# A change to a kernel

A Trainium2 kernel in raw Bass. Each change is traced through the code before it is run; then its result is given, and at the end why.

## The inputs

From the reference program:

~~~python
D_MODEL = 2048
BATCH = 1
SEQ = 256
DEPTH = 2
D_MIX = D_MODEL
HEAD_DIM = 128
N_HEADS_A = 8
N_HEADS_B = 8
D_A = N_HEADS_A * HEAD_DIM
D_B = N_HEADS_B * HEAD_DIM
IDX_HEADS = 16
IDX_DIM = 64
TOPK_MAX = 256
Q_BLOCK = 128
RET_CHUNK = 128
N_BUCKETS = 32
MAX_EXACT = 16
MAX_DISTANCE = 128
ROPE_BASE = 10000.0
EPS = 1e-6
IN_SIZES = (D_A, HEAD_DIM, HEAD_DIM, D_A, IDX_HEADS * IDX_DIM, IDX_DIM, IDX_HEADS, D_B, D_B, D_B, D_B)
N_IN = 2 * D_A + 2 * HEAD_DIM + IDX_HEADS * IDX_DIM + IDX_DIM + IDX_HEADS + 4 * D_B
DEPTH_2 = 1
PLE_DIM = 256
D_CONV = D_MODEL // 2
CONV_K = 3
D_REC = D_MODEL // 2
HG_HEAD_DIM = 128
HG_HEADS = D_REC // HG_HEAD_DIM
HG_VDIM = D_REC // HG_HEADS
CHUNK = 64
LB_FLOOR = 1e-30
IN_SPLITS = [D_CONV, D_CONV, D_CONV, D_CONV,
             D_REC, D_REC, D_REC, D_REC,
             D_MODEL, D_MODEL]
IN_COLS = sum(IN_SPLITS)
_drawn_inputs = setup_inputs
def setup_inputs(seed=0):
    out = dict(first_inputs(seed))
    for name, value in second_inputs(seed + 1).items():
        if name != "x":
            out[name + "_2"] = value
    return out
def setup_inputs(seed=0):
    import zlib
    import numpy as np
    out = dict(_drawn_inputs(seed))
    spreads = {}
    factors = {'q_norm_gain': 8.0,
     'k_norm_gain': 8.0,
     'ret_norm_gain': 4.968,
     'norm_mix_g_2': 4.236,
     'hg_norm_g_2': 64.0,
     'ple_norm_g_2': 64.0,
     'final_norm_g_2': 7.743,
     'p_2': 8.0,
     'w_ple_gate_2': 8.0,
     'w_ple_proj_2': 8.0}
    for name, (base, spread) in spreads.items():
        noise = np.random.default_rng([zlib.crc32(name.encode()), seed]).standard_normal(out[name].shape)
        drawn = base * np.exp(spread * noise) if base else spread * noise
        out[name] = __import__('jax').numpy.asarray(drawn.astype(out[name].dtype))
    for name, factor in factors.items():
        out[name] = (out[name] * factor).astype(out[name].dtype)
    return out
~~~

## The kernel

This version passes the check below. Parts that the changes do not touch are left out, as marked.

~~~python
from contextlib import ExitStack, contextmanager
import math
import numpy as np
import concourse.bass as bass
from concourse import mybir
F32 = mybir.dt.float32
F32R = mybir.dt.float32r
I32 = mybir.dt.int32
U8 = mybir.dt.uint8
ALU = mybir.AluOpType
ACT = mybir.ActivationFunctionType
AX = mybir.AxisListType.X
ds = bass.ds
P = 128
D = 2048
S = 256
M = S // P
KT = D // P
DEPTH = 2
HD = 128
NH = 8
# ... lines 22 to 24 left out
NB = 32
# ... lines 26 to 28 left out
CH = 512
# ... lines 30 to 44 left out
C_ID = 0
C_MASK = C_ID + P
C_INV = C_MASK + 2 * P
C_QG = C_INV + HD // 2
# ... lines 49 to 56 left out
for _n, _k in (("c", 16), ("norm_mix_g_2", 16), ("hg_norm_g_2", 8), ("ple_norm_g_2", 16), ("conv_w_2", 24),
               ("lb_param_2", 8), ("ret_norm_gain", 16), ("q_norm_gain", 2), ("k_norm_gain", 2)):
    V2[_n] = (_at, _k)
# ... lines 60 to 68 stand in the diff
    k[:, C_ID:C_ID + P] = np.eye(P)
    r = np.arange(P)
# ... lines 71 to 90 left out
class Seen:
    def __init__(self, eng, sem, start=0):
        self.eng, self.sem, self.n, self.i, self.per, self.base = eng, sem, start, None, 0, 0
    def next(self, more=1):
        self.n += more
        return self.n + self.base if self.i is None else self.i * self.per + (self.base + self.n)
    def skip(self, n):
        self.n += n
    def ahead(self, n):
        v = self.next(n)
        self.n -= n
        return v
@contextmanager
def loop(eng, turns, per):
    with eng.Fori(0, turns) as i:
        for s, n in per.items():
            s.i, s.per, s.base, s.n = i, n, s.n, 0
        yield i
        for s, n in per.items():
            assert s.n == n, (s.sem, s.n, n)
            s.i, s.n, s.base = None, s.base + turns * n, 0
def bc(ap, n):
    return ap.unsqueeze(len(ap.shape)).broadcast_to([*ap.shape, n])
def build(nc, x, c, positions, rel_bias, norm_gain, w_mod, b_mod, w_in, q_norm_gain, k_norm_gain, ret_norm_gain,
# ... lines 115 to 117 left out
    with ctx:
# ... lines 119 to 123 left out
        ht_hi = sb("ht_hi", [P, KT, S], F32R)
        ht_lo = sb("ht_lo", [P, KT, S], F32R)
        proj = sb("proj", [P, M, 8192])
# ... lines 127 to 133 left out
        modc = sb("modc", [P, DEPTH * 48])
        acol = sb("acol", [P, DEPTH * KT])
        lbc = sb("lbc", [P, 3 * NH])
        cs = proj[:, 1, N_IN + 384:N_IN + 640].rearrange("p (a m d) -> p a m d", a=2, m=M)
        xn = sb("xn", [P, 2, M, P])
# ... lines 139 to 144 left out
        ident = kst[:, C_ID:C_ID + P]
# ... lines 146 to 157 left out
        pcol_i = proj[:, 1, 2560:2562].bitcast(I32)
        pcol = proj[:, 1, 2562:2564]
# ... lines 160 to 165 stand in the diff
            return vcol[:, P + V2[n][0] + i:P + V2[n][0] + i + k]
        bias = scr[:, 0:3072].rearrange("p (h k) -> p h k", h=NH)
# ... lines 168 to 172 left out
        ttmp2 = scr[:, 5632:6144].rearrange("p (b t) -> p b t", b=2)
# ... lines 174 to 193 left out
        def level_views(dst, src):
            for n in range(LEVELS):
                h = 64 >> n
# ... lines 197 to 202 stand in the diff
        gates = nc.dram_tensor("gates", (DEPTH * KT, P), F32, kind="Internal").ap()
# ... lines 204 to 211 left out
        raw_landed = [sem(f"raw_landed{j}") for j in range(RAW)]
# ... lines 213 to 224 left out
        gate_out = sem("gate_out")
        gate_bc = sem("gate_bc")
# ... lines 227 to 233 left out
        turn_in = sem("turn_in")
        turned = sem("turned")
        turn_hi = sem("turn_hi")
        turn_lo = sem("turn_lo")
# ... lines 238 to 303 left out
        p_landed = sem("p_landed")
        fin_g = sem("fin_g")
# ... lines 306 to 321 left out
        REC, GATES, CONV = 4096, 8192, 0
# ... lines 323 to 325 left out
        def _(sp):
# ... lines 327 to 385 left out
            sp.dma_start(out_rows, proj[:, :, 0:D]).then_inc(s_out, 16)
            sp.wait_ge(s_out, 16)
        @block.tensor
        def _(pe):
            pe.sem_inc(split_used, SPL)
            pe.sem_inc(turned, 2)
# ... lines 392 to 395 left out
            pe.sem_inc(cv_turned, 2)
# ... lines 397 to 406 stand in the diff
                        for u, kt in enumerate(kts):
                            for m in range(M):
                                hi_m, lo_m = (a[:, kt, m * P:(m + 1) * P] for a in (ht_hi, ht_lo))
                                start, stop = x % group == 0 and u == 0, x % group == group - 1 and u == len(kts) - 1
                                o = acc[:, buf, m, 0:width]
                                pe.matmul(o, hi_m, w_hi[:, slot, u, 0:width], start=start, stop=False)
                                pe.matmul(o, hi_m, w_lo[:, slot, u, 0:width], start=False, stop=False)
                                mm = pe.matmul(o, lo_m, w_hi[:, slot, u, 0:width], start=False, stop=stop)
                        mm.then_inc(split_used, 1)
                        if x // 8 < mods and x % 8 == 7:
                            pe.wait_ge(raw_read, lo.next(2))
                            mod_sums(x // 8 % 2)
                        elif x // 8 < mods and x % 2:
                            lo.skip(2)
                        if side:
                            side(t, x, first)
                if drain:
                    pe.wait_ge(acc_taken, taken.ahead(2))
                per = {taken: len(halves) // group, lo: len(halves) + 8 * mods}
                if mods:
# ... lines 427 to 435 stand in the diff
                        body(i, False)
            def chunk_halves(n):
                return [(h % SPL, (2 * h, 2 * h + 1)) for h in range(8)] * n
            def turn(n):
                with loop(pe, n, {t_in: 2, t_lo: 2}):
                    for b in range(2):
                        pe.wait_ge(turn_in, t_in.next())
                        pe.wait_ge(turn_lo, t_lo.next())
                        for m in range(M):
                            tr = pe.transpose(tps[:, b, m * P:(m + 1) * P], xn[:, b, m, :], ident)
                        tr.then_inc(turned, 1)
# ... lines 447 to 449 left out
            pe.transpose(tps[:, 0, P:P + NV2], xn[0:NV2, 0, 0, :], ident[0:NV2, 0:NV2]).then_inc(vec_turned, 1)
# ... lines 451 to 505 left out
            def heads(t, x, first):
# ... lines 507 to 509 left out
                for b in range(2):
# ... lines 511 to 521 left out
                    if x % 8 == 5:
                        pe.wait_ge(probs_ready, prb.next())
                        for n in range(3):
                            tr = pe.transpose(tps[:, b, n * P:(n + 1) * P], lg[:, b, n * P:(n + 1) * P], ident)
                        tr.then_inc(probs_turned, 1)
# ... lines 527 to 533 left out
            def retention():
                with loop(pe, 4, {rd: 2, rq: 2, rs: 2, rt: 2}) as i:
                    for b in range(2):
                        pe.wait_ge(rot_done, rd.next())
                        for w in range(2):
                            for m in range(M):
                                tr = pe.transpose(tps[:, b, w * S + m * P:w * S + (m + 1) * P], rqk[:, b, w, m, :], ident)
                        tr.then_inc(rqk_turned, 1)
# ... lines 542 to 547 left out
                    for b in range(2):
# ... lines 549 to 551 left out
                        pe.matmul(sps[:, b, P:S], rst[:, b, P:S], v[0], start=True, stop=False)
# ... lines 553 to 561 stand in the diff
                gemm(2, chunk_halves(2), 8, side=heads, side_per={a: 4 for a in (qn, qtr, prb, ptr, yr)}, drain=False)
                gemm(1, chunk_halves(2), 8, mods=2 * (l == 0), drain=False)
                gemm(1, chunk_halves(1), 8, width=TAIL, drain=False)
                pe.wait_ge(mod_taken, m_taken.ahead(1))
                pe.wait_ge(acc_taken, taken.ahead(2))
                pe.transpose(tps[0:KT, 0, 0:P], modc[:, l * 48 + 32:l * 48 + 48], ident).then_inc(gate_turned, 1)
# ... lines 568 to 576 stand in the diff
                pe.wait_ge(hg_x2, hx2.next())
# ... lines 578 to 599 left out
            def hgrn(t, x, first):
# ... lines 601 to 604 left out
                if n == 1:
# ... lines 606 to 608 left out
                    for b in range(2):
                        for m in range(M):
                            tr = pe.transpose(tps[:, 0, b * S + m * P:b * S + (m + 1) * P], xn[:, b, m, :], ident)
                    tr.then_inc(hg_turned, 1)
# ... lines 613 to 615 left out
            def conv():
                with loop(pe, 4, {cin: 2, cy: 2}):
                    for b in range(2):
                        pe.wait_ge(cv_in, cin.next())
                        pe.wait_ge(cv_y, cy.next())
                        for m in range(M):
                            pe.transpose(tps[:, b, m * P:(m + 1) * P], xn[:, b, m, :], ident)
# ... lines 623 to 630 stand in the diff
                         side_per={s: 2 for s in (hin, hx1, hx2, hat_r, haxr, hyr)})
                    hgrn_scores()
# ... lines 633 to 651 stand in the diff
        @block.scalar
        def _(act):
            act.sem_inc(acc_taken, 2)
            act.sem_inc(ret_taken, 2)
            act.dma_start(prow_i, positions.partition_broadcast(P)).then_inc(s_pos, 16)
# ... lines 657 to 659 left out
            act.dma_start(rbt, rel_bias.rearrange("b h -> (b h)").partition_broadcast(P)).then_inc(s_rb, 16)
# ... lines 661 to 664 left out
            t_out = Seen(act, turned, 2)
            def link(ins):
                ins.then_inc(act_link, 1)
# ... lines 668 to 674 stand in the diff
                    evac(g, b)
                def body(t, first):
                    for x in range(nh):
                        j = x // halves % RAW
                        if x // 8 < mods:
                            j = 2 * j % RAW
                            if x % halves == 0:
                                landed[j + 1].skip(16)
                        if x % halves == 0:
                            act.wait_ge(raw_landed[j], landed[j].next(16))
                        act.wait_ge(split_used, slot_free.next())
# ... lines 686 to 691 stand in the diff
                                take(t * gb + g, g % 2)
                            if first and x < group and prior:
                                at, n = prior
                                act.wait_ge(split_used, results.next(8))
                                at(n, n % 2)
                        if side:
                            side(t, x, first)
                body(0, True)
                if turns > 1:
                    per = {slot_free: nh, results: nh if evac else 0, **(side_per or {})}
                    per.update({s: 16 * nh // (RAW * halves) + 16 * mods for s in landed})
                    with loop(act, turns - 1, per) as i:
                        body(i + 1, False)
                if not evac:
# ... lines 706 to 723 stand in the diff
                    act.activation(proj[:, m, 0:D], xres[:, m, :], ACT.Square, accum_out=st[:, m:m + 1])\
                       .then_inc(act_link, 1)
                act.wait_ge(act_link, linked.next(2))
                act.activation(st[:, 2:4], st[:, 0:2], ACT.Sqrt, bias=eps, scale=1.0 / D).then_inc(root_ready, 1)
            act.wait_ge(vec_turned, 1)
            link(act.activation(vcol[:, :], tps[:, 0, 0:P + NV2], ACT.Copy))
            act.activation(v2("c", 0, KT), v2("c", 0, KT), ACT.Silu).then_inc(vec_ready, 1)
            act.wait_ge(rot_ready, 1)
            act.activation(cs[:, 1, :, :], ang, ACT.Sin).then_inc(rot_done, 1)
            act.activation(cs[:, 0, :, :], ang_n, ACT.Sin, bias=kst[:, C_HPI:C_HPI + 1]).then_inc(rot_done, 1)
# ... lines 734 to 749 left out
            def bias_beside(first, n, x, steps):
                for k in range(x * n * NH // steps, (x + 1) * n * NH // steps):
                    bias_product(first + k // NH, k % NH)
# ... lines 753 to 755 left out
            gtu, grd, gout = Seen(act, gate_turned), Seen(act, gate_rows), Seen(act, gate_out)
            def bias_done():
                act.wait_ge(bias_added, 2 + 2 * NB)
            def to_proj(width=CH, func=ACT.Copy, base=0, step=CH, wait=None):
                def evac(g, b):
                    if wait:
                        wait()
                    act.activation(proj[:, :, ds(base + g * step, width)], acc[:, b, :, 0:width], func)\
                       .then_inc(acc_taken, 1)
                return evac
            for l in range(DEPTH):
                if l == 0:
                    act.wait_ge(s_x, 16)
# ... lines 769 to 782 stand in the diff
                def index_relu():
# ... lines 784 to 786 left out
                def index_queries():
                    act.wait_ge(qi_turned, qtn.next())
# ... lines 789 to 800 stand in the diff
                        a, z = (4, 9) if x == 4 else (0, 4)
                        act.wait_ge(sums_ready, rr.next())
                        act.activation(st[:, 24:42].rearrange("p (m h) -> p m h", m=M)[:, :, a:z],
                                       st[:, 4:22].rearrange("p (m h) -> p m h", m=M)[:, :, a:z],
                                       ACT.Sqrt, bias=eps, scale=1.0 / HD).then_inc(root_ready, 1)
# ... lines 806 to 808 left out
                    if x == 14:
                        act.wait_ge(k_turned, ktn.next())
                        act.activation(ktile, tps[:, 0, S:2 * S], ACT.Copy, scale=v2("k_norm_gain", l)).then_inc(kt_ready, 1)
                def probs_columns():
                    for b in range(2):
                        act.wait_ge(probs_turned, pbt.next())
                        act.activation(pt[:, b, :], tps[:, b, 0:384], ACT.Copy).then_inc(pt_ready, 1)
                def heads(t, x, first):
# ... lines 817 to 824 left out
                    if n == 7:
                        for b in range(2):
                            act.wait_ge(max_ready, mx.next())
                            act.activation(lg[:, b, 0:P], lg[:, b, 0:P], ACT.Exp, bias=st[:, 44 + 2 * b:45 + 2 * b],
                                           accum_out=st[:, 48 + 2 * b:49 + 2 * b])
                            act.activation(lg[:, b, P:384], lg[:, b, P:384], ACT.Exp, bias=st[:, 45 + 2 * b:46 + 2 * b],
                                           accum_out=st[:, 49 + 2 * b:50 + 2 * b]).then_inc(probs_ready, 1)
# ... lines 832 to 838 stand in the diff
                split(2, 16, 8, evac=up8, side=heads, side_per={qnt: 4, mx: 4, pbt: 4}, prior=(ends, 1), flush=False)
                probs_columns()
                split(1, 16, 8, evac=up12, mods=2 * (l == 0), prior=(up8, 3), flush=False)
                split(1, 8, 8, width=TAIL, evac=to_proj(TAIL, base=NCH * CH), prior=(up12, 1))
                act.wait_ge(gate_turned, gtu.next())
                act.activation(ttmp[0:KT, 0:P], tps[0:KT, 0, 0:P], ACT.Copy).then_inc(gate_rows, 1)
                act.wait_ge(gate_rows, grd.next())
                act.dma_start(gates[l * KT:(l + 1) * KT, :], ttmp[0:KT, 0:P]).then_inc(gate_out, 16)
                act.wait_ge(acc_taken, first_acc + NCH + 1)
                act.activation(proj[:, :, GB:GB + DA], proj[:, :, GB:GB + DA], ACT.Silu).then_inc(ga_ready, 1)
                with loop(act, 4, {rqt_t: 2, rout: 2, rvar: 1}) as i:
# ... lines 850 to 853 left out
                    for b in range(2):
                        act.wait_ge(ret_out, rout.next())
                        for m in range(M):
                            r = act.activation(ro[:, b, m, :], sps[:, b, m * P:(m + 1) * P], ACT.Copy,
                                               scale=kst[:, ds(C_QG + m * NH + 2 * i + b, 1)])
# ... lines 859 to 873 stand in the diff
                act.wait_ge(hg_a, hga.next())
                act.activation(hax, tps[:, 0, 0:P], ACT.Copy).then_inc(hg_axr, 1)
            def hgrn_squares():
                act.wait_ge(hg_o, hgo.next())
                for m in range(M):
                    act.activation(hy[:, m, :], tps[:, 1, S + m * P:S + (m + 1) * P], ACT.Square,
                                   scale=HD ** -0.5, accum_out=st[:, m:m + 1]).then_inc(hg_ss, 1)
            def hgrn(t, x, first):
# ... lines 882 to 885 left out
                if n == 3:
# ... lines 887 to 889 left out
                    act.activation(hq, tps[:, 0, 0:S], ACT.Copy).then_inc(hg_sig, 1)
# ... lines 891 to 900 left out
            for col, n in W2_PARTS:
                if col == CONV:
                    def evac(g, b):
                        act.activation(cg2[:, :, ds(g * CH, CH)], acc[:, b, :, :], ACT.Copy).then_inc(acc_taken, 1)
                else:
                    evac = to_proj(func=ACT.Sigmoid if col == GATES else ACT.Copy, base=4096 if col == GATES else 0)
                if col == GATES:
                    split(n // 2, 16, 8, evac=evac, side=hgrn, side_per={s: 2 for s in (hgt, hgf, hgd1, hgd2, hga, hgo)})
# ... lines 909 to 915 stand in the diff
                    act.activation(proj[:, :, 0:1024], proj[:, :, 0:1024], ACT.Silu).then_inc(ga_ready, 1)
# ... lines 917 to 921 left out
            with loop(act, 4, {cvt: 2, cvc: 2}) as i:
                for b in range(2):
                    act.wait_ge(cv_turned, cvt.next())
                    act.activation(ut[:, b, 2:258], tps[:, b, 0:S], ACT.Copy).then_inc(cv_u, 1)
                for b in range(2):
# ... lines 927 to 943 stand in the diff
                act.activation(proj[:, m, 0:D], xres[:, m, :], ACT.Square, accum_out=st[:, m:m + 1]).then_inc(act_link, 1)
            act.wait_ge(act_link, linked.next(2))
            act.activation(st[:, 2:4], st[:, 0:2], ACT.Sqrt, bias=eps, scale=1.0 / D).then_inc(root_ready, 1)
        @block.vector
        def _(dve):
            dve.sem_inc(raw_read, 8)
            dve.sem_inc(mod_taken, 1)
            dve.sem_inc(turn_lo, 2)
# ... lines 952 to 958 left out
            linked = Seen(dve, dve_link)
            def link(ins):
                ins.then_inc(dve_link, 1)
                dve.wait_ge(dve_link, linked.next())
            hi = Seen(dve, hi_ready)
# ... lines 964 to 970 stand in the diff
                    evac(g, b)
                def body(t, first):
                    for x in range(nh):
                        j = x // halves % RAW
                        if x // 8 < mods:
                            j = 2 * j % RAW
                        dve.wait_ge(hi_ready, hi.next())
                        dve.tensor_tensor(w_lo[:, x % SPL, :, 0:width],
# ... lines 979 to 984 stand in the diff
                            mod_take(t * mods + x // 8 - 1 + mod_at[0])
                        if prior_mod and first and x == 3:
# ... lines 987 to 995 left out
                if turns > 1:
                    per = {hi: nh, results: nh if evac else 0, **(side_per or {})}
# ... lines 998 to 1007 left out
                else:
                    results.skip(turns * nh)
                mod_at[0] += turns * mods
# ... lines 1011 to 1039 stand in the diff
            dve.tensor_copy(prow, prow_i)
            link(dve.tensor_copy(pcol, pcol_i))
# ... lines 1042 to 1066 left out
            dve.tensor_tensor(lb_t[:, 0, :], lp, lp, ALU.subtract).then_inc(lb_stats, 1)
# ... lines 1068 to 1094 left out
            def mod_take(cm):
                dve.wait_ge(mod_summed, m_sum.next())
                dve.tensor_tensor(modc[:, ds(cm * 4, 4)], tps[:, 1, 0:4], vcol[:, ds(V1["b_mod"][0] + cm * 4, 4)],
                                  ALU.add).then_inc(mod_taken, 1)
# ... lines 1099 to 1123 left out
            for l in range(DEPTH):
                dve.wait_ge(mod_taken, mtk.next(8 if l == 0 else 12))
# ... lines 1126 to 1132 stand in the diff
                        dve.wait_ge(dots_used, du.next())
                        for m in range(M):
# ... lines 1135 to 1154 left out
                def scales(a, z):
                    dve.wait_ge(root_ready, root.next())
                    dve.reciprocal(st[:, 4:22].rearrange("p (m h) -> p m h", m=M)[:, :, a:z],
                                   st[:, 24:42].rearrange("p (m h) -> p m h", m=M)[:, :, a:z]).then_inc(rstd_ready, 1)
                tiles = [idx[:, 0:P], idx[:, P:384]]
                def norms_and_selection(t, x, first):
                    if x == 0 or x == 2:
                        index_sum(6 + x // 2)
                    if x == 2:
                        dve.wait_ge(dots_used, du.ahead(1))
# ... lines 1165 to 1195 left out
                def heads(t, x, first):
                    if x % 8 == 3 and not (first and x < 8):
                        outputs(t * (-4 * HD) + (GA + (4 if x > 8 else 10) * HD))
                    if x % 8 == 6:
                        for b in range(2):
                            dve.wait_ge(scores_ready, sc.next())
                            dve.wait_ge(lb_ready, lbr.next())
                            link(dve.scalar_tensor_tensor(lg[:, b, :], sps[:, b, 0:384], SCALE, lb_s[:, b, :],
                                                          ALU.mult, ALU.add))
                            dve.tensor_reduce(st[:, 44 + 2 * b:45 + 2 * b], lg[:, b, 0:P], AX, ALU.max, negate=True)\
                               .then_inc(logits_ready, 1)
# ... lines 1207 to 1213 stand in the diff
                split(1, 16, 8, side=norms_and_selection, prior_mod=l == 0)
                dve.wait_ge(ga_ready, gar.next())
                split(2, 16, 8, side=heads, side_per={sc: 4, lbr: 4, prb: 4, ho: 4, linked: 8})
# ... lines 1217 to 1221 left out
                with loop(dve, 4, {rsr: 2, rtk: 2, rrt: 1, linked: 3}) as i:
# ... lines 1223 to 1239 left out
                    for n in range(4):
                        r = dve.tensor_scalar(ro[:, n // 2, n % 2, :], ro[:, n // 2, n % 2, :], mv[:, n, 0:1],
                                              st[:, 4 + n:5 + n], ALU.subtract, ALU.mult)
                    link(r)
                    for b in range(2):
# ... lines 1245 to 1264 stand in the diff
            def hgrn_merge():
# ... lines 1266 to 1311 left out
            for col, n in W2_PARTS:
                accs.skip(n)
                if col == GATES:
                    dve.wait_ge(ga_ready, gar.next(2))
                    link(dve.memset(hat, 0.0))
                    split(n // 2, 16, 8, side=hgrn,
                          side_per={hsg: 2, hln: 2, hwr: 2, har: 2, hrt: 2, hbd: 2, linked: 12})
# ... lines 1319 to 1325 stand in the diff
            with loop(dve, 4, {cuu: 2, chh: 2, cll: 2, linked: 6}) as i:
# ... lines 1327 to 1336 left out
                for b in range(2):
                    dve.wait_ge(cv_hi, chh.next())
                    at = ds(2 * i + b, 1)
# ... lines 1340 to 1360 stand in the diff
            dve.tensor_tensor(xres[:, :, :], xres[:, :, :], proj[:, :, 0:D], ALU.add).then_inc(x_ready, 1)
            dve.wait_ge(root_ready, root.next())
            link(dve.reciprocal(st[:, 22:24], st[:, 2:4]))
            dve.wait_ge(fin_g, 16)
# ... lines 1365 to 1368 left out
        def _(pool):
            pool.sem_inc(x_ready, 2)
            pool.sem_inc(bias_added, 2)
            linked = Seen(pool, pool_link)
            def link(ins):
                ins.then_inc(pool_link, 1)
                pool.wait_ge(pool_link, linked.next())
            prod, badd = Seen(pool, bias_product_ready), Seen(pool, bias_added)
            def bias_sum(n):
                with loop(pool, n, {prod: 2, badd: 2}):
                    for b in range(2):
                        pool.wait_ge(bias_product_ready, prod.next())
                        pool.wait_ge(bias_added, badd.next())
                        o = bias[:, 4 * b:4 * b + 4, :]
                        pool.tensor_tensor(o, o, btmp[:, b, :, :], ALU.add).then_inc(bias_added, 1)
# ... lines 1384 to 1392 left out
            def turn(n, make):
                with loop(pool, n, {xfree: 2}) as i:
                    for b in range(2):
                        pool.wait_ge(turned, xfree.next())
                        make(xn[:, b, :, :], 2 * i + b).then_inc(turn_in, 1)
# ... lines 1398 to 1407 left out
            for l in range(DEPTH):
# ... lines 1409 to 1422 stand in the diff
                pool.wait_ge(rstd_ready, rstd.next())
# ... lines 1424 to 1429 stand in the diff
                pool.wait_ge(rstd_ready, rstd.next())
                pool.wait_ge(mb_ready, mbr.next(2))
                pool.wait_ge(k_turned, ktn.next(2))
                with loop(pool, 2, {qnf: 4, lbf: 4}) as i:
                    for n in range(4):
# ... lines 1435 to 1439 left out
                        pool.tensor_tensor(lb_s[:, b, :], bias[:, ds(h, 1), :].rearrange("p a k -> p (a k)"), mb,
                                           ALU.add).then_inc(lb_ready, 1)
# ... lines 1442 to 1449 left out
                with loop(pool, 4, {rqf: 2, linked: 2, rdone: 2}) as i:
                    for b in range(2):
# ... lines 1452 to 1459 left out
                        pool.tensor_tensor(rqk[:, b, :, :, half:HD], t4[2], t4[3], ALU.add).then_inc(rot_done, 1)
# ... lines 1461 to 1534 left out
~~~

## The check

Each version is built for the chip and then run in the instruction-level simulator with its race detector on. The run must end, and the outputs must be finite and agree with the reference within bounds. A version can fail by a data race, a semaphore race, a deadlock, NaN or inf, wrong values, a read of memory that it has not written, or a refusal by the build. The simulator fills memory that was never written with NaN and refuses most reads of bytes that still belong to an earlier tile.

## Change 1, to the kernel above

~~~diff
--- before.py
+++ after.py
@@ -60,9 +60,12 @@
     _at += _k
 NV2 = _at
 LEVELS = 7
-B_BESIDE = 12
+B_BESIDE = 13
 RAW = 4
-B_FIRST = 15
+B_FIRST, B_A, B_B = 14, 9, 6
+B_C = NB - B_FIRST - B_A - B_B
+RAW = 4
+B_FIRST = 12
 SPL = 4
 def constants():
     k = np.zeros((P, C_N), np.float32)
@@ -160,6 +163,8 @@
         ang = proj[:, 1, 2564:2692].rearrange("p (m d) -> p m d", m=M)
         ang_n = proj[:, 1, 2692:2820].rearrange("p (m d) -> p m d", m=M)
         lb_t = proj[:, 1, 2820:2836].rearrange("p (a h) -> p a h", a=2)
+        def one(ap, k):
+            return ap[:, k:k + 1]
         def v1(n, i=0, k=1):
             return vcol[:, V1[n][0] + i:V1[n][0] + i + k]
         def v2(n, i=0, k=1):
@@ -197,6 +202,10 @@
                 dv, sv = (a.rearrange("p (n two t) -> p n two t", two=2, t=h) for a in (dst[:, n, :], src))
                 yield (n, (dv[:, :, 0, :], sv[:, :, 0, :]), (dv[:, :, 1, :], sv[:, :, 1, :]),
                        sv[:, :, 0, h - 1:h].broadcast_to([P, S // (2 * h), h]))
+        def of_layer(l):
+            return lambda k: (one(acol, l * KT + k), one(modc, l * 48 + k))
+        def of_outputs(l):
+            return lambda k: (None if k < NH else v2("ret_norm_gain", l * NH + k - NH), None)
         acc = ctx.enter_context(nc.psum_tensor("acc", [P, 2, M, CH], F32))
         tps = ctx.enter_context(nc.psum_tensor("tps", [P, 2, CH], F32))
         sps = ctx.enter_context(nc.psum_tensor("sps", [P, 2, CH], F32))
@@ -397,10 +406,25 @@
             lo = Seen(pe, raw_read, 8)
             taken = Seen(pe, acc_taken)
             t_in, t_lo = Seen(pe, turn_in), Seen(pe, turn_lo)
-            def gemm(turns, halves, group, width=CH, side=None, side_per=None, mods=0, drain=True):
+            def gemm(turns, halves, group, width=CH, side=None, side_per=None, mods=0, drain=True,
+                     turning=None):
+                def turn_pair(p):
+                    for k in (2 * p, 2 * p + 1):
+                        pe.wait_ge(turn_in, t_in.next())
+                        pe.wait_ge(turn_lo, t_lo.next())
+                        for m in range(M):
+                            tr = pe.transpose(tps[:, k % 2, m * P:(m + 1) * P], xn[:, k % 2, m, :], ident)
+                        tr.then_inc(turned, 1)
                 def body(t, first):
                     for x, (slot, kts) in enumerate(halves):
                         buf = x // group % 2
+                        if turning is not None and first and x < 8:
+                            if x == 0 and turning == 0:
+                                turn_pair(0)
+                            if x < 7 and 2 * x + 2 >= turning:
+                                turn_pair(x + 1)
+                            if x == 7:
+                                pe.wait_ge(turn_lo, t_lo.ahead(2))
                         if x % group == 0:
                             pe.wait_ge(acc_taken, taken.next())
                         pe.wait_ge(raw_read, lo.next())
@@ -427,9 +451,9 @@
                     per[m_taken] = mods
                 if turns == 1:
                     body(0, True)
-                elif side:
+                elif side or turning is not None:
                     body(0, True)
-                    with loop(pe, turns - 1, {**per, **side_per}) as i:
+                    with loop(pe, turns - 1, {**per, **(side_per or {})}) as i:
                         body(i + 1, False)
                 else:
                     with loop(pe, turns, per) as i:
@@ -553,9 +577,7 @@
                         pe.matmul(sps[:, b, P:S], rst[:, b, S:S + P], v[1], start=False,
                                   stop=True).then_inc(ret_out, 1)
             for l in range(DEPTH):
-                turn(KT // 2)
-                pe.wait_ge(turn_lo, t_lo.ahead(2))
-                gemm(1, chunk_halves(2), 8, mods=2)
+                gemm(1, chunk_halves(2), 8, mods=2, turning=0)
                 gemm(1, chunk_halves(2), 8, mods=2, side=index_start, drain=False)
                 gemm(1, chunk_halves(2), 8, mods=2 * (l == 0), side=index, drain=False)
                 gemm(1, chunk_halves(2), 8, side=sparse_keys, drain=False)
@@ -568,9 +590,7 @@
                 pe.wait_ge(gate_rows, gt.next())
                 retention()
                 pe.wait_ge(ret_taken, rt.ahead(2))
-                turn(KT // 2)
-                pe.wait_ge(turn_lo, t_lo.ahead(2))
-                gemm(2, chunk_halves(2), 8, mods=2 * (l == 0))
+                gemm(2, chunk_halves(2), 8, mods=2 * (l == 0), turning=0)
             hin, hx1, hx2, hat_r, haxr, hyr = (Seen(pe, s) for s in (hg_in, hg_x1, hg_x2, hg_at, hg_axr, hg_y))
             def hgrn_scores():
                 pe.wait_ge(hg_x1, hx1.next())
@@ -623,8 +643,6 @@
                             tr = pe.transpose(tps[:, b, S + m * P:S + (m + 1) * P], lgc[:, b, m, :], ident)
                         tr.then_inc(cv_turned, 1)
             lgc = scr[:, 3584:4096].rearrange("p (b m d) -> p b m d", b=2, m=M)
-            turn(KT // 2)
-            pe.wait_ge(turn_lo, t_lo.ahead(2))
             for col, n in W2_PARTS:
                 if col == GATES:
                     gemm(n // 2, chunk_halves(2), 8, side=hgrn,
@@ -633,19 +651,13 @@
                     pe.wait_ge(hg_axr, haxr.next())
                     hgrn_out(NH - 1)
                 else:
-                    gemm(n // 2, chunk_halves(2), 8)
+                    gemm(n // 2, chunk_halves(2), 8, turning=0 if col == REC else None)
             conv()
             pe.wait_ge(cv_y, cy.ahead(2))
-            turn(NH // 2)
-            pe.wait_ge(turn_lo, t_lo.ahead(2))
             pe.wait_ge(cv_lo, 2 + 8)
-            gemm(4, chunk_halves(1), 4)
-            turn(KT // 2)
-            pe.wait_ge(turn_lo, t_lo.ahead(2))
-            gemm(2, chunk_halves(2), 8)
-            turn(KT // 2)
-            pe.wait_ge(turn_lo, t_lo.ahead(2))
-            gemm(2, chunk_halves(2), 8)
+            gemm(4, chunk_halves(1), 4, turning=NH)
+            gemm(2, chunk_halves(2), 8, turning=0)
+            gemm(2, chunk_halves(2), 8, turning=0)
             turn(1)
             pe.wait_ge(turn_lo, t_lo.ahead(2))
             gemm(1, [(j, (0, 1)) for j in range(4)], 1)
@@ -668,7 +680,7 @@
                 act.wait_ge(act_link, linked.next())
             linked = Seen(act, act_link)
             def split(turns, nh, group, width=CH, halves=2, evac=None, side=None, side_per=None, mods=0,
-                      prior=None, flush=True):
+                      prior=None, flush=True, turning=None, scales=None):
                 gb = nh // group
                 def take(g, b):
                     act.wait_ge(split_used, results.next(group))
@@ -686,6 +698,9 @@
                         act.activation(w_hi[:, x % SPL, :, 0:width],
                                        raw[:, j, 2 * (x % halves):2 * (x % halves) + 2, 0:width],
                                        ACT.Copy).then_inc(hi_ready, 1)
+                        if turning is not None and first and turning <= 2 * x < 16:
+                            for k in (2 * x, 2 * x + 1):
+                                turn_tile(k, *(scales(k) if scales else (None, None)))
                         if x % group == min(3, group - 1):
                             g = x // group - 1
                             if evac and not (first and x < group):
@@ -706,18 +721,11 @@
                     results.skip(turns * nh)
                 elif flush:
                     take(turns * gb - 1, (turns * gb - 1) % 2)
-            def turn(n, kt0=0, scale=None, bias=None):
-                with loop(act, n, {t_out: 2}) as i:
-                    for b in range(2):
-                        act.wait_ge(turned, t_out.next())
-                        o = ht_hi[:, ds(kt0 + 2 * i + b, 1), :].rearrange("p a t -> p (a t)")
-                        kw = {}
-                        if scale is not None:
-                            kw["scale"] = scale[:, ds(2 * i + b, 1)]
-                        if bias is not None:
-                            kw["bias"] = bias[:, ds(2 * i + b, 1)]
-                        act.activation(o, tps[:, b, 0:S], ACT.Copy if bias is None else ACT.Identity,
-                                       **kw).then_inc(turn_hi, 1)
+            def turn_tile(k, scale, bias):
+                act.wait_ge(turned, t_out.next())
+                kw = {n: v for n, v in (("scale", scale), ("bias", bias)) if v is not None}
+                act.activation(ht_hi[:, k, :], tps[:, k % 2, 0:S], ACT.Copy if bias is None else ACT.Identity,
+                               **kw).then_inc(turn_hi, 1)
             xr = Seen(act, x_ready, 2)
             def row_sums(n_x):
                 for m in range(M):
@@ -769,14 +777,14 @@
                 else:
                     act.wait_ge(x_ready, xr.next(4))
                 row_sums(l)
-                turn(KT // 2, scale=acol[:, l * KT:(l + 1) * KT], bias=modc[:, l * 48:l * 48 + KT])
                 first_acc = 2 + (NCH + 1 + 4) * l
                 def bias_a1(t, x, first):
                     if l == 0:
-                        bias_beside(B_FIRST, B_BESIDE, x, 32)
+                        if x >= 8:
+                            bias_beside(B_FIRST, B_A, x - 8, 24)
                 def index_keys(t, x, first):
                     if l == 0:
-                        bias_beside(B_FIRST, B_BESIDE, 16 + x, 32)
+                        bias_beside(B_FIRST, B_A, 8 + x, 24)
                     if x == 15:
                         act.wait_ge(k_turned, ktn.next())
                         act.activation(kit, tps[:, 0, 0:S], ACT.Copy).then_inc(kt_ready, 1)
@@ -789,12 +797,14 @@
                     act.activation(qt, tps[:, 0, :].rearrange("p (b t) -> p b t", b=2), ACT.Copy).then_inc(qit_ready, 1)
                 def index(t, x, first):
                     if l == 0:
-                        bias_beside(B_FIRST + B_BESIDE, NB - B_FIRST - B_BESIDE, x, 16)
+                        bias_beside(B_FIRST + B_A, B_B, x, 16)
                     if x >= 4 and x % 2 == 0:
                         index_relu()
                     if x % 4 == 2:
                         index_queries()
                 def norms(t, x, first):
+                    if l == 0 and 6 <= x < 14:
+                        bias_beside(B_FIRST + B_A + B_B, B_C, x - 6, 8)
                     if x == 0 or x == 2:
                         index_relu()
                     if x == 4 or x == 13:
@@ -832,7 +842,7 @@
                 down6, down4, down2 = (to_proj(base=a * CH, step=-CH) for a in (6, 4, 2))
                 ends = to_proj(base=0, step=7 * CH)
                 up8, up12 = to_proj(base=8 * CH, wait=bias_done if l == 0 else None), to_proj(base=12 * CH)
-                split(1, 16, 8, evac=down6, mods=2, side=bias_a1, flush=False)
+                split(1, 16, 8, evac=down6, mods=2, side=bias_a1, flush=False, turning=0, scales=of_layer(l))
                 split(1, 16, 8, evac=down4, mods=2, side=index_keys, prior=(down6, 1), flush=False)
                 split(1, 16, 8, evac=down2, mods=2 * (l == 0), side=index, prior=(down4, 1), flush=False)
                 split(1, 16, 8, evac=ends, side=norms, prior=(down2, 1), flush=False)
@@ -859,15 +869,14 @@
                         r.then_inc(ret_taken, 1)
                     act.wait_ge(ret_var, rvar.next())
                     act.activation(st[:, 0:4], mv[:, :, 1], ACT.Sqrt, bias=eps).then_inc(ret_root, 1)
-                turn(NH // 2)
-                turn(NH // 2, kt0=NH, scale=v2("ret_norm_gain", l * NH, NH))
-                act.wait_ge(gate_out, gout.next(16))
-                act.dma_start(proj[:, 0, 0:D], gates[l * KT:(l + 1) * KT, :].rearrange("k p -> (k p)")
-                              .partition_broadcast(P)).then_inc(gate_bc, 16)
-                split(2, 16, 8, mods=2 * (l == 0))
+                def gate_rows_in(t, x, first):
+                    if first and x == 4:
+                        act.wait_ge(gate_out, gout.next(16))
+                        act.dma_start(proj[:, 0, 0:D], gates[l * KT:(l + 1) * KT, :].rearrange("k p -> (k p)")
+                                      .partition_broadcast(P)).then_inc(gate_bc, 16)
+                split(2, 16, 8, mods=2 * (l == 0), side=gate_rows_in, turning=0, scales=of_outputs(l))
             act.wait_ge(x_ready, xr.next(4))
             row_sums(2)
-            turn(KT // 2, scale=v2("norm_mix_g_2", 0, KT))
             hgt, hgf, hgd1, hgd2, hga, hgo = (Seen(act, s) for s in (hg_turned, hg_f, hg_d1, hg_d2, hg_a, hg_o))
             hgt.skip(1)
             def hgrn_cross():
@@ -909,7 +918,8 @@
                     hgrn_cross()
                     hgrn_squares()
                 else:
-                    split(n // 2, 16, 8, evac=evac)
+                    split(n // 2, 16, 8, evac=evac, turning=0 if col == REC else None,
+                          scales=lambda k: (v2("norm_mix_g_2", k), None))
                 ngroups += n
                 if col == REC:
                     act.wait_ge(acc_taken, ngroups)
@@ -927,17 +937,15 @@
                     act.wait_ge(cv_y, cvc.next())
                     act.activation(ht_hi[:, ds(2 * i + b, 1), :].rearrange("p a t -> p (a t)"), ct[:, b, :],
                                    ACT.Copy).then_inc(cv_hi, 1)
-            turn(NH // 2, kt0=NH, scale=v2("hg_norm_g_2", 0, NH))
-            split(4, 8, 4)
-            turn(KT // 2)
+            split(4, 8, 4, turning=NH, scales=lambda k: (v2("hg_norm_g_2", k - NH), None))
             act.dma_start(proj[:, :, 6144:6400], p_2[0, 0].rearrange("(m p) d -> p m d", p=P)).then_inc(p_landed, 16)
             act.dma_start(proj[:, 0, 4096:6144], final_norm_g_2.partition_broadcast(P)).then_inc(fin_g, 16)
-            split(2, 16, 8)
+            split(2, 16, 8, turning=0)
             act.wait_ge(acc_taken, ngroups + 8 + 4)
             row_sums(3)
-            turn(KT // 2, scale=v2("ple_norm_g_2", 0, KT))
-            split(2, 16, 8, evac=to_proj(func=ACT.Sigmoid))
-            turn(1)
+            split(2, 16, 8, evac=to_proj(func=ACT.Sigmoid), turning=0, scales=lambda k: (v2("ple_norm_g_2", k), None))
+            for k in range(2):
+                turn_tile(k, None, None)
             split(1, 4, 1, halves=1, evac=to_proj(base=2048))
             act.wait_ge(x_ready, 2 + 8 + 1)
             for m in range(M):
@@ -964,7 +972,7 @@
             results = Seen(dve, split_used, SPL)
             t_hi, t_lo = Seen(dve, turn_hi), Seen(dve, turn_lo)
             def split(turns, nh, group, width=CH, halves=2, evac=None, side=None, side_per=None, mods=0,
-                      prior_mod=False, keep_mod=False):
+                      prior_mod=False, keep_mod=False, turning=None, scales=None):
                 gb = nh // group
                 def take(g, b):
                     dve.wait_ge(split_used, results.next(group))
@@ -979,6 +987,9 @@
                                           raw[:, j, 2 * (x % halves):2 * (x % halves) + 2, 0:width],
                                           w_hi[:, x % SPL, :, 0:width].bitcast(F32), ALU.subtract).then_inc(raw_read, 1)
                         own.skip(1)
+                        if turning is not None and first and turning <= 2 * x < 16:
+                            for k in (2 * x, 2 * x + 1):
+                                turn_tile(k, *(scales(k) if scales else (None, None)))
                         if x % halves == 0:
                             m_land[j].skip(16)
                         if mods and x % 8 == 3 and not (first and x < 8):
@@ -1011,29 +1022,20 @@
                 if mods and not keep_mod:
                     mod_take(mod_at[0] - 1)
             owners = {}
-            def turn(n, kt0=0, scale=None, bias=None):
-                per = {t_hi: 2}
+            def turn_tile(k, scale, bias):
+                dve.wait_ge(turn_hi, t_hi.next())
+                b, h, o = k % 2, ht_hi[:, k, :].bitcast(F32), ht_lo[:, k, :]
                 if bias is not None:
-                    per.update({linked: 2, t_lo: 2})
+                    dve.wait_ge(turn_lo, t_lo.next())
+                    link(dve.tensor_scalar(ttmp2[:, b, :], tps[:, b, 0:S], scale, bias, ALU.mult, ALU.add))
+                    r = dve.tensor_tensor(o, ttmp2[:, b, :], h, ALU.subtract)
+                elif scale is not None:
+                    r = dve.scalar_tensor_tensor(o, tps[:, b, 0:S], scale, h, ALU.mult, ALU.subtract)
                 else:
-                    t_lo.skip(2 * n)
-                with loop(dve, n, per) as i:
-                    for b in range(2):
-                        dve.wait_ge(turn_hi, t_hi.next())
-                        at = ds(kt0 + 2 * i + b, 1)
-                        h = ht_hi[:, at, :].rearrange("p a t -> p (a t)").bitcast(F32)
-                        o = ht_lo[:, at, :].rearrange("p a t -> p (a t)")
-                        if bias is not None:
-                            dve.wait_ge(turn_lo, t_lo.next())
-                            link(dve.tensor_scalar(ttmp2[:, b, :], tps[:, b, 0:S], scale[:, ds(2 * i + b, 1)],
-                                                   bias[:, ds(2 * i + b, 1)], ALU.mult, ALU.add))
-                            r = dve.tensor_tensor(o, ttmp2[:, b, :], h, ALU.subtract)
-                        elif scale is not None:
-                            r = dve.scalar_tensor_tensor(o, tps[:, b, 0:S], scale[:, ds(2 * i + b, 1)], h,
-                                                         ALU.mult, ALU.subtract)
-                        else:
-                            r = dve.tensor_tensor(o, tps[:, b, 0:S], h, ALU.subtract)
-                        r.then_inc(turn_lo, 1)
+                    r = dve.tensor_tensor(o, tps[:, b, 0:S], h, ALU.subtract)
+                if bias is None:
+                    t_lo.skip(1)
+                r.then_inc(turn_lo, 1)
             dve.wait_ge(s_pos, 48)
             dve.wait_ge(s_const, 32)
             dve.tensor_copy(lvm[:, :, :], scr[:, 5376:6016].rearrange("p (n t) -> p n t", t=P))
@@ -1126,7 +1128,6 @@
                 link(dve.scalar_tensor_tensor(acol[:, l * KT:(l + 1) * KT], modc[:, l * 48 + KT:l * 48 + 2 * KT], 1.0,
                                               v1("norm_gain", l * KT, KT), ALU.add, ALU.mult))
                 row_scale()
-                turn(KT // 2, scale=acol[:, l * KT:(l + 1) * KT], bias=modc[:, l * 48:l * 48 + KT])
                 def index_sum(k):
                     for e in range(2):
                         dve.wait_ge(relu_ready, rl.next())
@@ -1207,7 +1208,7 @@
                             dve.tensor_reduce(st[:, 45 + 2 * b:46 + 2 * b], lg[:, b, P:384], AX, ALU.max, negate=True)\
                                .then_inc(max_ready, 1)
                 mods = 2 * (l == 0)
-                split(1, 16, 8, mods=2, keep_mod=True)
+                split(1, 16, 8, mods=2, keep_mod=True, turning=0, scales=of_layer(l))
                 split(1, 16, 8, mods=2, prior_mod=True, keep_mod=True)
                 link(dve.memset(idx, 0.0))
                 split(1, 16, 8, mods=mods, side=index, prior_mod=True, keep_mod=True)
@@ -1245,20 +1246,17 @@
                         g = proj[:, :, ds(GB + (2 * i + b) * HD, HD)]
                         r = dve.tensor_tensor(g, g, ro[:, b, :, :], ALU.mult)
                         r.then_inc(yb_ready, 1)
-                turn(NH // 2)
-                turn(NH // 2, kt0=NH, scale=v2("ret_norm_gain", l * NH, NH))
-                dve.wait_ge(gate_bc, 16 * (l + 1))
                 def gated(g, b):
+                    dve.wait_ge(gate_bc, 16 * (l + 1))
                     dve.wait_ge(x_ready, xfree.next())
                     dve.tensor_tensor(proj[:, 1, b * 1024:(b + 1) * 1024].rearrange("p (m n) -> p m n", m=M),
                                       acc[:, b, :, :],
                                       proj[:, 0, ds(g * CH, CH)].unsqueeze(1).broadcast_to([P, M, CH]),
                                       ALU.mult).then_inc(acc_taken, 1)
                 owners[gated] = {xfree: 2}
-                split(2, 16, 8, evac=gated, mods=2 * (l == 0))
+                split(2, 16, 8, evac=gated, mods=2 * (l == 0), turning=0, scales=of_outputs(l))
                 accs.skip(4)
             row_scale()
-            turn(KT // 2, scale=v2("norm_mix_g_2", 0, KT))
             hsg, hln, hwr, har, hrt = (Seen(dve, s) for s in (hg_sig, hg_ln, hg_w, hg_a, hg_rstd))
             bsc = hb.rearrange("p (m t) -> p m t", m=M)
             lfs = hs[:, 0:S].rearrange("p (m t) -> p m t", m=M)
@@ -1319,7 +1317,8 @@
                     hgrn_merge()
                     hgrn_y(NH - 1)
                 else:
-                    split(n // 2, 16, 8)
+                    split(n // 2, 16, 8, turning=0 if col == REC else None,
+                          scales=lambda k: (v2("norm_mix_g_2", k), None))
             dve.memset(ut, 0.0).then_inc(cv_hi, 1)
             cuu, chh, cll = Seen(dve, cv_u), Seen(dve, cv_hi, 1), Seen(dve, cv_lo)
             cw = v2("conv_w_2", 0, 24)
@@ -1340,21 +1339,19 @@
                     dve.tensor_tensor(ht_lo[:, at, :].rearrange("p a t -> p (a t)"), ct[:, b, :],
                                       ht_hi[:, at, :].rearrange("p a t -> p (a t)").bitcast(F32),
                                       ALU.subtract).then_inc(cv_lo, 1)
-            turn(NH // 2, kt0=NH, scale=v2("hg_norm_g_2", 0, NH))
             def merge(g, b):
                 gt = proj[:, :, ds(4096 + b * 2048 + (g - b) * (CH // 2), CH)]
                 dve.tensor_tensor(gt, acc[:, b, :, :], gt, ALU.mult).then_inc(acc_taken, 1)
-            split(4, 8, 4, evac=merge)
-            turn(KT // 2)
+            split(4, 8, 4, evac=merge, turning=NH, scales=lambda k: (v2("hg_norm_g_2", k - NH), None))
             def add_x(g, b):
                 xs = xres[:, :, ds(g * CH, CH)]
                 dve.tensor_tensor(xs, acc[:, b, :, :], xs, ALU.add).then_inc(acc_taken, 1)
-            split(2, 16, 8, evac=add_x)
+            split(2, 16, 8, evac=add_x, turning=0)
             row_scale()
-            turn(KT // 2, scale=v2("ple_norm_g_2", 0, KT))
             accs.skip(8 + 4)
-            split(2, 16, 8)
-            turn(1)
+            split(2, 16, 8, turning=0, scales=lambda k: (v2("ple_norm_g_2", k), None))
+            for k in range(2):
+                turn_tile(k, None, None)
             split(1, 4, 1, halves=1)
             dve.wait_ge(acc_taken, accs.next(8))
             link(dve.tensor_tensor(proj[:, :, 0:D], proj[:, :, 0:D], proj[:, :, D:2 * D], ALU.mult))
@@ -1409,14 +1406,14 @@
                 pool.wait_ge(rstd_ready, rstd.next())
                 turn(KT // 2, x_tile)
                 if l == 0:
-                    bias_sum(B_BESIDE - 2)
+                    bias_sum(B_A - 2)
                 pool.wait_ge(acc_taken, accs.next(3))
                 pool.wait_ge(turned, xfree.ahead(2))
                 for e in range(2):
                     r = pool.tensor_copy(xn[:, 0, :, 64 * e:64 * e + 64], proj[:, :, KI:KI + ID])
                 r.then_inc(k_ready, 1)
                 if l == 0:
-                    bias_sum(NB - B_FIRST - B_BESIDE + 2)
+                    bias_sum(B_B + 2)
                 pool.wait_ge(idx_ready, idr.next())
                 causal(idx, -3e38, idx_causal)
                 pool.wait_ge(acc_taken, accs.next(3))
@@ -1424,6 +1421,8 @@
                 rs9 = st[:, 4:22].rearrange("p (m h) -> p m h", m=M)
                 pool.tensor_tensor(xn[:, 1, :, :], proj[:, :, KA:KA + HD], bc(rs9[:, :, 8], HD), ALU.mult)\
                     .then_inc(k_ready, 1)
+                if l == 0:
+                    bias_sum(B_C)
                 pool.wait_ge(sel_ready, slr.next())
                 causal(mb, -1e30, mb_ready)
                 pool.wait_ge(acc_taken, accs.next())
~~~

### Trace

1. The hunks in order.
- Constants: `B_BESIDE` 13; `B_FIRST, B_A, B_B = 14, 9, 6`; `B_C` from these; `RAW = 4` again; then `B_FIRST = 12`.
- Helpers `one`, `of_layer`, `of_outputs`: column slices of `acol`, `modc`, `vcol`.
- PE `gemm`: new `turning`, transposes of `xn` into `tps` inside the first body; the separate `turn(...)` calls and their `turn_lo` waits go, except `turn(1)`.
- ACT `split`: `turn_tile` after each `w_hi` copy; loop `turn` removed; bias products split into `B_A`, `B_B`, `B_C`; gate-row DMA moved to `x == 4` of the output split.
- DVE `split`: `turn_tile` after each `w_lo`; `gate_bc` wait moves into `gated`.
- Pool: `bias_sum(B_A - 2)`, `bias_sum(B_B + 2)`, and a new `bias_sum(B_C)`.

2. Constants, evaluated as Python does. `B_C = NB - B_FIRST - B_A - B_B` runs while `B_FIRST` is 14: 32 - 14 - 9 - 6 = 3. The later `B_FIRST = 12` does not recompute it. At build time the values are 12, 9, 6, 3. Do they cover NB = 32? The sum is 30, and it was 15 + 12 + 5 = 32 before. This is followed in step 7.

3. PE interleave, `turning=0`. At x=0, `turn_pair(0)` makes tiles 0 and 1, and `turn_pair(1)` makes tiles 2 and 3. Is `ht_lo` of tiles 0 and 1 ready before matmul 0? `turn_lo` starts at 2 from `dve.sem_inc(turn_lo, 2)`. The waits for tiles 0 to 3 are 1, 2, 3, 4, and 3 and 4 need tiles 0 and 1 finished. At x=3, `turn_pair(4)` waits up to 10, so tiles 6 and 7 are finished. At x=7 there is no pair, and `pe.wait_ge(turn_lo, t_lo.ahead(2))` asks for 18, which is all 16 tiles. `mod_sums`, which writes `tps[:, 1, 0:4]`, comes after that wait, so it does not overwrite an unread tile.

Does ACT block the cycle? ACT x=0 copies `w_hi` slot 0 and then turns tiles 0 and 1; its x=4 needs matmul 0. Matmul 0 needs only tiles 0 and 1, finished after ACT x=0 and DVE x=0, plus the issue of tiles 2 and 3, whose `tps` banks DVE has released. DVE x=0 waits `hi_ready`, posted before ACT's tile. No cycle is present.

With `turning=NH`, PE's first pair is `2 * x + 2 >= 8`, x=3, tiles 8 and 9. ACT and DVE take them at x=4 through `turning <= 2 * x < 16`. PE x=4 makes tiles 10 and 11 and waits for tiles 8 and 9 before its matmul. The counts agree. The body is executed once outside the loop because of `elif side or turning is not None`, so the `t_in` and `t_lo` counters stay outside `per`.

4. Overwriting `ht_hi` while an older gemm reads it: ACT waits `turned`, posted by a transpose issued after those matmuls. The Trainium skill's TensorE page says matmuls start and complete in program order, and a transpose is a matmul, so the older reads have ended. `ht_lo` follows `turn_hi`, which follows `turned`. In `turn_tile` on DVE the bias form keeps the `turn_lo` wait for `ttmp2` and the `link` between write and read. The non-bias form does `t_lo.skip(1)` per tile, the old 2 per pair. Scale and bias operands are `[P, 1]`: `acol[:, k:k+1]`, `modc[:, k:k+1]`, and `v2(n, k)` with k=1. Those are legal.

5. Gate rows. The DMA into `proj[:, 0, 0:D]` is issued at `first and x == 4`, after `turn_tile(9)`. Does Pool still read those columns? From the input sizes GA starts at 1024 + 256 = 1280 and ends at 2304, and it feeds tiles 0 to 7. Those are turned before tile 9, so the reads have ended. Tiles 8 to 15 come from GB, which lies past D. `gated` writes `proj[:, 1, 0:2048]` only after group 0, whose x=7 matmul needs every tile, and it waits `gate_bc` at 16 * (l + 1). Closed for the printed lines; Pool's `make` functions are left out.

6. ACT products. `bias_a1` skips x < 8 and then covers steps 0 to 7 of 24, and `index_keys` covers steps 8 to 23: 9 * 8 = 72 products, buckets 12 to 20. `index` gives 6 buckets, 21 to 26. `norms` at 6 <= x < 14 gives steps 0 to 7 of 8: 24 products, buckets 27 to 29. Buckets 30 and 31 are never started at `bias_beside(B_FIRST + B_A + B_B, B_C, ...)`.

Pool's printed sums are 9 - 2 = 7, 6 + 2 = 8 and 3, in total 18 turns of two increments, 36 increments. The earlier sum call is left out. The old printed calls had 12 - 2 = 10 and 5 + 2 = 7, 17 turns, so the old unseen part held 15 turns, equal to the old `B_FIRST`. Under the new value 12 it holds 12, provided that unseen line is written with that name. ACT and Pool also agree with each other then: 27 buckets of products before `norms`, 12 + 7 + 8 = 27 sums before the third call, then 3 and 3. Nothing hangs up to here.

7. Who waits for the whole? `bias_done` has `act.wait_ge(bias_added, 2 + 2 * NB)`, a target of 66. Increments are 2 at the start from `pool.sem_inc(bias_added, 2)` and two per turn. The old count was 2 + 2 * 32 = 66, exactly the target. The new count is 2 + 2 * (12 + 7 + 8 + 3) = 62.

Could another increment fill four? The only printed ones are `pool.sem_inc` and the one in `bias_sum`, and the exact match of the old total leaves no spare. If the unseen line held a literal 15, Pool would instead wait for products that ACT's printed calls do not make. A literal 15 on both sides would instead lift the total to 68, with three buckets summed twice and 30 and 31 missing; the name `B_FIRST` in the printed start index makes that unlikely.

8. Where the wait is met: `up8 = to_proj(base=8 * CH, wait=bias_done if l == 0 else None)` is called in layer 0 by `split(2, 16, 8, evac=up8, side=heads, ...)`, at the first result of that split or soon after. ACT stops at 66 with the semaphore at 62. It then posts no `acc_taken`, PE waits for a free `acc` buffer, and DVE waits for `hi_ready`. Pool has no `bias_sum` left that could raise the count. The stop does not depend on timing.

9. Remaining places. `gemm(n // 2, chunk_halves(2), 8, turning=0 if col == REC else None)` relies on REC being first in `W2_PARTS`, which is left out. PE, ACT and DVE test the same name, so they agree. The final `turn(1)` on PE pairs with two `turn_tile` calls on ACT and DVE. These come after the layer 0 stop in any case.

10. Weighing. The transpose interleave traces clean. The stale `B_C` beside the overriding `B_FIRST = 12` leaves two buckets uncounted. Missing buckets would also give wrong bias values, but the wait for 66 comes first and is certain on every schedule. The forecast is a hang of ACT in `bias_done` in layer 0, with the other engines behind it. The remaining doubt is the unprinted first part of the bias work.

Verdict before the run: it deadlocks (chance of passing: 4 in 100).

### Result

The version deadlocked.

~~~text
DeadlockException: Deadlock detected!
simulate(): machine quiescent with 9 timeline(s) still parked — deadlock:
  The program has branches, so an instruction said to be still to come may never run.
  Core 0: ACT is stuck at I-9652 (Activation, kernel.py:771): bias_added (Sem128) is 62 and must be >= 66. Everything found on this core that adds to it has run; PL I-15359 (TensorTensor, kernel.py:1380) is the last in program order.
  Core 0: PL is stuck at I-16502 (FusedRegOps, just before kernel.py:1439): logits_ready (Sem156) is 4 and must be >= 5. DVE I-12670 (TensorReduce, kernel.py:1206) would add 1, but comes 5 instructions after I-12661, where DVE is stuck; 13 more instructions would add to it.
  Core 0: DVE is stuck at I-12661 (TensorTensor, kernel.py:986): hi_ready (Sem112) is 76 and must be >= 77. ACT I-9655 (Activation, kernel.py:698) would add 1, but comes 2 instructions after I-9652, where ACT is stuck; 423 more instructions would add to it.
  Core 0: SP is stuck at I-16297 (FusedRegOps, just before kernel.py:352): raw_read (Sem113) is 196 and must be >= 198. DVE I-12661 (TensorTensor, kernel.py:986) would add 1, but DVE is stuck at it; 503 more instructions would add to it.
  Core 0: PE is stuck at I-2255 (EventSemaphore, just before kernel.py:543): qt_ready (Sem153) is 2 and must be >= 3. ACT
~~~

## Trying a fix

Steps 2 and 7 already found this fault: `bias_added` at 62 against 66 is the two turns lost through the stale `B_C` of 3. The remainder must follow the final `B_FIRST`; computing it there gives 5 and keeps the count of 12 that this run completed.

~~~diff
--- before.py
+++ after.py
@@ -64,7 +64,7 @@
 RAW = 4
 B_FIRST, B_A, B_B = 14, 9, 6
-B_C = NB - B_FIRST - B_A - B_B
 RAW = 4
 B_FIRST = 12
+B_C = NB - B_FIRST - B_A - B_B
 SPL = 4
 def constants():
~~~

With `B_C` at 5 the turns are 12 + 7 + 8 + 5 = 32, so `bias_added` reaches 66 and buckets 30 and 31 are added. In `norms` ACT makes 40 products, five at each of eight steps, and Pool sums them in five turns. Neither side's order changes. The remaining risk is a later fault, in the second block or the final `turn_tile` calls, that the stop in layer 0 hid. Chance of passing: 85 in 100.

The patched version failed with a data race.

~~~text
RaceCondition: Single-core race (core 0)
READ(proj) without proper synchronization with prior op WRITE(proj) that updates fin_g to 16, but this READ only waited on fin_g >= 0. The prior op is SDMA packets on HWDGE queue of Activation (qActDynamicHW) engines 0,1,2,3,4,5,6,7,8,9,10,11,12,13,14,15 (#10 on engine 0).
Prior Instruction I-11430 : ACT DMACopy out=[dt.float32@proj_set+4096:[[16384, 128], [1, 2048]]] in=[dt.float32@in_final_norm_g_2_set:[[0, 128], [1, 2048]]] queue=qActDynamicHW mode=Copy oob_is_err=True cce_op=AluOpType.bypass single_packet=False ant_dge_precooked=True  update:S[fin_g]+=16
Current Instruction I-15007 : DVE TensorTensor out=[dt.float32@proj_set:R[DVE_tmp_15014][[16384, 128], [8192, 2], [1, 512]]] in=[dt.float32@acc_set:[[2048, 128], [1, 1024]], dt.float32@proj_set:R[DVE_tmp_15014][[16384, 128], [8192, 2], [1, 512]]] op=AluOpType.mult  update:S[acc_taken]++1
~~~

### A second try, on top of the first

The first fault is gone: no wait on `bias_added` is reported, and a race it hid now shows. ACT's DMACopy I-11430 writes `proj[:, 0, 4096:6144]` and raises `fin_g`; DVE's I-15007, the multiply of `merge`, reads the gates from column 4096 on. Before the change, ACT's `turn(KT // 2)` stood in front of both DMAs and waited `turned` for tiles likely built from the merged gates. The change moved those waits into the next `split`, so the DMAs run ahead of `merge`. The `p_2` DMA into columns 6144 to 6399 has lost the same waits, and with them, likely, its order after Pool's reads of the merged gates. Both need all 16 `turn_tile` waits first; placing them behind that `split` supplies these, whereas x = 7 would need a side function.

~~~diff
--- before.py
+++ after.py
@@ -939,7 +939,7 @@
                                    ACT.Copy).then_inc(cv_hi, 1)
             split(4, 8, 4, turning=NH, scales=lambda k: (v2("hg_norm_g_2", k - NH), None))
+            split(2, 16, 8, turning=0)
             act.dma_start(proj[:, :, 6144:6400], p_2[0, 0].rearrange("(m p) d -> p m d", p=P)).then_inc(p_landed, 16)
             act.dma_start(proj[:, 0, 4096:6144], final_norm_g_2.partition_broadcast(P)).then_inc(fin_g, 16)
-            split(2, 16, 8, turning=0)
             act.wait_ge(acc_taken, ngroups + 8 + 4)
             row_sums(3)
~~~

By the end of that `split` ACT has waited `turned` for tiles 0 to 15, so both DMAs follow the transposes and, likely, Pool's reads of the merged gates. Semaphore counts stay as they were. A waiter on `p_landed` or `fin_g` that this `split` needed would deadlock; the printed `fin_g` wait comes at the end of DVE's program, and `p_landed` is likely for the last two tiles. A further fault may remain in the tail. Chance of passing: 86 in 100.

The patched version passed the check.

The pass confirms both repairs together: the full bias count and the later DMAs. It was not run on a chip. The patch cures the faults but orders more than needed: ACT now issues both DMAs after its last `w_hi` copy of that `split`, although all 16 `turn_tile` waits have been made by `x == 7` of its first body. "Both need all 16 `turn_tile` waits" is not shown by the printed lines: columns 6144 to 6399 are two tiles wide, so the `p_2` DMA likely needs fewer. Pool's reads were guessed from left-out lines.

## Why change 1 failed

A name in Python keeps the value it was given; a later assignment to one of its terms does not change it. Before the change the shares added to `NB`. A chip would hang too (not run): the Trainium skill's "Debugging Trainium Hangs" names an unsatisfiable semaphore wait as a cause.

For the second fault the rule is that a DMA comes after another engine's access only through waits that its issuing engine has made before issuing it. ACT's `turn(KT // 2)` supplied them before the change.

The trace in hindsight. The forecast was right, by the right cause. Steps 2, 6 and 7 decided it, and recounted their numbers hold.

Step 8 is false in one detail: "PE waits for a free `acc` buffer". The message has PE on `qt_ready`, at 2 with 3 needed. Its place for ACT, "at the first result of that split", agrees with `hi_ready` at 76: 64 halves of four splits plus 12.

Step 7 rested on the left-out first Pool share; the reported 62, with Pool past all its sums, fits 12, not a literal 15. The patched version keeps the transpose interleave and the moved gate-row DMA, so the check accepts what steps 3 to 5 closed.

Step 10's "The transpose interleave traces clean" is false. No step asked what else the removed ACT turns had ordered, apart from the gate rows of step 5. The first run stopped in layer 0, before the `p_2` and `final_norm_g_2` DMAs could show; the second run reported the race on the latter.

To carry over. When a change re-splits a fixed amount of work over named constants, evaluate the assignments in order, watching for a name reassigned after another was derived from it. Then add the shares and compare the semaphore total with the wait for the whole, here `2 + 2 * NB`. When a change moves a wait, list each later instruction that the wait had held back, on that engine and on the engines that wait for it.
